# A change to a kernel

A Trainium2 kernel in raw Bass for eight cores. Each change is traced through the code before it is run; then its result is given, and at the end why.

## The inputs

From the reference program:

~~~python
D_MODEL = 1024
BATCH = 8
SEQ = 2048
DEPTH = 1
GRID_W = 64
NA_HEADS = 8
NA_HEAD_DIM = 64
NA_WIN_ROWS = 8
NA_WIN_COLS = 16
DIFF_HEADS = 4
DIFF_QK_DIM = 64
DIFF_V_DIM = 2 * DIFF_QK_DIM
Q_BLOCK = 128
MEM_TOKENS = 256
MEM_HEADS = 4
MEM_HEAD_DIM = 128
D_FF = 2816
N_BRANCH = 3
NORM_EPS = 1e-6
NA_WIDTH = NA_HEADS * NA_HEAD_DIM
DIFF_QK_WIDTH = DIFF_HEADS * 2 * DIFF_QK_DIM
DIFF_V_WIDTH = DIFF_HEADS * DIFF_V_DIM
MEM_WIDTH = MEM_HEADS * MEM_HEAD_DIM
IN_WIDTH = 3 * NA_WIDTH + 2 * DIFF_QK_WIDTH + DIFF_V_WIDTH + MEM_WIDTH
def setup_inputs(seed: int = 0) -> dict:
    key = jax.random.key(seed)
    ks = jax.random.split(key, 32)
    f32 = jnp.float32
    nrm = lambda k, shape, scale: jax.random.normal(k, shape, f32) * scale
    gain = lambda k, shape: 1.0 + 0.05 * jax.random.normal(k, shape, f32)
    L, D = DEPTH, D_MODEL
    return {
        "x": jax.random.normal(ks[0], (BATCH, SEQ, D), f32),
        "mem": jax.random.normal(ks[1], (BATCH, MEM_TOKENS, D), f32),
        "ffn1_norm": gain(ks[2], (L, D)),
        "ffn1_w_gate": nrm(ks[3], (L, D, D_FF), D ** -0.5),
        "ffn1_w_up": nrm(ks[4], (L, D, D_FF), D ** -0.5),
        "ffn1_w_down": nrm(ks[5], (L, D_FF, D), D_FF ** -0.5),
        "mix_norm": gain(ks[6], (L, D)),
        "w_in": nrm(ks[7], (L, D, IN_WIDTH), D ** -0.5),
        "na_rpb": nrm(ks[8], (L, NA_HEADS, 2 * NA_WIN_ROWS - 1, 2 * NA_WIN_COLS - 1), 0.1),
        "diff_lambda_q1": nrm(ks[9], (L, DIFF_QK_DIM), 0.1),
        "diff_lambda_k1": nrm(ks[10], (L, DIFF_QK_DIM), 0.1),
        "diff_lambda_q2": nrm(ks[11], (L, DIFF_QK_DIM), 0.1),
        "diff_lambda_k2": nrm(ks[12], (L, DIFF_QK_DIM), 0.1),
        "diff_subln": gain(ks[13], (L, DIFF_V_DIM)),
        "mem_norm": gain(ks[14], (L, D)),
        "w_mem_kv": nrm(ks[15], (L, D, 2 * MEM_WIDTH), D ** -0.5),
        "w_gate": nrm(ks[16], (L, D, N_BRANCH * D), D ** -0.5),
        "b_gate": nrm(ks[17], (L, N_BRANCH * D), 0.01),
        "w_br_na": nrm(ks[18], (L, NA_WIDTH, D), NA_WIDTH ** -0.5),
        "w_br_diff": nrm(ks[19], (L, DIFF_V_WIDTH, D), DIFF_V_WIDTH ** -0.5),
        "w_br_mem": nrm(ks[20], (L, MEM_WIDTH, D), MEM_WIDTH ** -0.5),
        "w_out": nrm(ks[21], (L, D, D), D ** -0.5),
        "ffn2_norm": gain(ks[22], (L, D)),
        "ffn2_w_gate": nrm(ks[23], (L, D, D_FF), D ** -0.5),
        "ffn2_w_up": nrm(ks[24], (L, D, D_FF), D ** -0.5),
        "ffn2_w_down": nrm(ks[25], (L, D_FF, D), D_FF ** -0.5),
        "final_norm": gain(ks[26], (D,)),
    }
~~~

## The kernel

This version passes the check below. Parts that the changes do not touch are left out, as marked.

~~~python
import contextlib
import numpy as np
import concourse.bass as bass
import concourse.mybir as mybir
from concourse.bass_utils import run_bass_kernel_spmd
F32 = mybir.dt.float32
BF16 = mybir.dt.bfloat16
AF = mybir.ActivationFunctionType
ALU = mybir.AluOpType
S = 2048
D = 1024
NT = 16
KD = 8
# ... lines 14 to 16 left out
LAM_INIT = 0.2
SLOPES = [2.0 ** (-8.0 * (i + 1) / 4) for i in range(4)]
# ... lines 19 to 22 left out
SEMS = (
    ["xa0", "xa1", "xa2", "xa3", "x1", "x2", "x3", "par", "mwq", "ident", "mem", "wkv0", "wkv1", "nab", "wout", "gfin",
     "wsl0", "wsl1", "wm0", "wm1", "out0", "out1", "out2", "out3", "eps", "setup"]
    + [f"n{s}_{k}" for s in (1, 2, 3, 4) for k in ("ss", "ln", "rstd", "hb", "tr", "hT", "ob")]
# ... lines 27 to 37 stand in the diff
        return [(kt, 5 + 4 * t + kt) for kt in range(4)]
    if t >= 14:
        return [(kt, 13 + 4 * (t - 14) + (kt - 12)) for kt in range(12, 16)]
    return [(kt, kt - t + 2) for kt in range(t - 2, t + 3)]
# ... lines 42 to 47 left out
def build_nab(rpb):
    out = np.empty((8, 21, 128, 128), np.float32)
    idx = np.arange(128)
    for v, (t, kt) in enumerate(na_variant_reps()):
        qr = 2 * t + idx // 64
# ... lines 53 to 76 left out
def build_nc():
    nc = bass.Bass("TRN2", target_bir_lowering=False)
    def din(name, shape):
        return nc.dram_tensor(name, list(shape), F32, kind="ExternalInput").ap()
# ... lines 81 to 86 left out
    wgate_d = din("w_gate", [D, 3072])
    wbr_d = [din("w_br_mem", [512, D]), din("w_br_na", [512, D]), din("w_br_diff", [512, D])]
    wout_d = din("w_out", [D, D])
    NPAR = 441
# ... lines 91 to 94 left out
    qaug_d = din("qaug", [2, 4, 512])
    corr_d = din("corr", [128, 4, 128])
# ... lines 97 to 99 left out
    hT = nc.alloc_sbuf_tensor("hT", [128, KD, S], BF16)
    par = nc.alloc_sbuf_tensor("par", [128, NPAR], F32)
    identb = nc.alloc_sbuf_tensor("identb", [128, 128], BF16)
    stat = nc.alloc_sbuf_tensor("stat", [128, 64], F32)
    epsb = nc.alloc_sbuf_tensor("epsb", [128, 1], F32)
    RB = 110592
    R = nc.alloc_sbuf_tensor("R", [128, RB // 4], F32)
    def rv(off, nbytes, dt, pat=None, **kw):
        assert off % 4 == 0 and nbytes % 4 == 0 and off + nbytes <= RB
        v = R[:, off // 4:(off + nbytes) // 4]
        if dt is not F32:
            v = v.bitcast(dt)
        if pat:
            v = v.rearrange(pat, **kw)
        return v
    banks = [nc.alloc_psum_tensor("B%d" % i, [128, 512], F32) for i in range(3)]
    pairs = [nc.alloc_psum_tensor("P%d" % i, [128, 1024], F32) for i in range(2)]
    last_bank = nc.alloc_psum_tensor("B7", [128, 512], F32)
    def bk(i):
        if 3 <= i <= 6:
            return pairs[(i - 3) // 2][:, 512 * ((i - 3) % 2):512 * ((i - 3) % 2) + 512]
        return last_bank[:, :] if i == 7 else banks[i][:, :]
    def bkb(i):
        return bk(i).bitcast(BF16)
    def kpn(w2d):
        return w2d.rearrange("(k p) n -> p k n", p=128)
# ... lines 126 to 129 left out
    sublnc = stat[:, 37:38]
# ... lines 131 to 145 left out
    oT = rv(32768, 16384, BF16, "p (k n) -> p k n", k=4)
    junk_m = rv(86144, 2048, BF16)
    SB = 55296
    qT = rv(SB, 4096, BF16)
    nq = [rv(49152 + i * 8192, 4096, BF16) for i in range(2)]
    nk = [rv(53248 + i * 8192, 4096, BF16) for i in range(2)]
    notok = [rv(65536 + i * 256, 256, BF16) for i in range(8)]
    nw = [rv(67712 + i * 2048, 2048, BF16, "p (k n) -> p k n", k=KD) for i in range(3)]
    nE = [[rv(73856 + i * 2560 + hh * 1280, 1280, BF16) for hh in range(2)] for i in range(2)]
    nv = [rv(80000 + i * 4224, 4160, BF16, "p (t h c) -> p t h c", t=NT, h=2) for i in range(2)]
    nb = [rv(88448 + i * 10752, 10752, BF16) for i in range(2)]
    nbt = [b.rearrange("p (h v q) -> p h v q", h=2, v=21) for b in nb]
    wsl = [[rv(SB + 12416 + s * 6144 + i * 2048, 2048, BF16, "p (k n) -> p k n", k=KD) for i in range(3)]
# ... lines 159 to 168 left out
    wkvs = [rv(off, 8192, BF16, "p (k n) -> p k n", k=KD) for off in (40960, 32768)]
    wmq = [rv(24576 + h * 2048, 2048, BF16, "p (k n) -> p k n", k=KD) for h in range(4)]
    mv = rv(65536, 2112, BF16, "p (t h c) -> p t h c", t=2, h=4)
    mq = [rv(49152 + h * 4096, 4096, BF16) for h in range(4)]
# ... lines 173 to 191 stand in the diff
    with contextlib.ExitStack() as es:
        sm = {n: es.enter_context(nc.semaphore(n)) for n in SEMS}
        block = es.enter_context(nc.Block())
# ... lines 195 to 199 left out
        def inverse_root(e, s, t0, nt, nth):
            e.activation(out=tmps[t0 // 4][:, t0 % 4:t0 % 4 + nt], in_=ss[:, t0:t0 + nt], func=AF.Ln, scale=1.0 / D,
                         bias=epsb[:, 0:1])._wait_ge(sm[f"n{s}_ss"], t0 + nt).then_inc(sm[f"n{s}_ln"], 1)
# ... lines 203 to 248 left out
        def dve_norm_tile(e, s, t, gcol):
            e.tensor_tensor(
# ... lines 251 to 253 left out
                op=ALU.mult)._wait_ge(sm[f"n{s}_tr"], t + 1).then_inc(sm[f"n{s}_hT"], 1)
# ... lines 255 to 263 left out
        def pool_ffn_pair(e, s, wg_d, wu_d, pi):
            sl = pi % 3
            if pi >= 3:
                e.wait_ge(sm[f"f{s}_up"], pair_done(pi - 3))
            e.dma_start(out=wgs[s][sl], in_=kpn(wg_d[:, pi * 256:(pi + 1) * 256])).then_inc(sm[f"f{s}_w{sl}"], 16)
            e.dma_start(out=wus[s][sl], in_=kpn(wu_d[:, pi * 256:(pi + 1) * 256])).then_inc(sm[f"f{s}_w{sl}"], 16)
        def pool_ffn_down(e, s, wd_d, gi):
# ... lines 271 to 274 left out
            elif s == 2:
                e.wait_ge(sm["wo_p"], 32)
# ... lines 277 to 284 left out
        def pe_ffn(e, s):
            for gi, grp in enumerate(GROUPS):
                ncg, c0, u0 = 2 * len(grp), 2 * grp[0], units_before(gi)
                for i, (cl, n) in enumerate(ffn_units(gi)):
                    u = u0 + i
                    pi, cc = grp[cl // 2], cl % 2
                    sl = pi % 3
                    pg, pu = bk(u % 2), bk(2 + u % 2)
                    if n == 0 and cc == 0:
                        e.wait_ge(sm[f"f{s}_w{sl}"], 32 * (pi // 3 + 1))
                    if u == 0 and s == 2:
                        e.wait_ge(sm["wo_x"], 32)
# ... lines 297 to 379 left out
        def act_mem_norm(e, i):
# ... lines 381 to 387 left out
            if i == 2:
                e.activation(out=tmps[0][:, 0:2], in_=ssm, func=AF.Ln, scale=1.0 / D,
                             bias=epsb[:, 0:1])._wait_ge(sm["m_ss"], 2).then_inc(sm["m_ln"], 1)
# ... lines 391 to 425 left out
        def pool_memkv(e):
# ... lines 427 to 429 left out
            for h in range(4):
                c0 = O_MQ + h * 128
                e.dma_start(out=wmq[h], in_=kpn(win_d[:, c0:c0 + 128])).then_inc(sm["mwq"], 16)
            e.wait_ge(sm["f1_up"], pair_done(10))
            e.dma_start(out=wkvs[1], in_=kpn(wkv_d[:, 512:1024])).then_inc(sm["wkv1"], 16)
# ... lines 435 to 462 left out
        def pe_mem(e):
            def project(i):
                h, n = i // 4, i % 4
                for k in range(KD):
                    ins = e.matmul(bk(2 if i in (1, 3) else 7), lhsT=wmq[h][:, k, :], rhs=hT[:, k, n * 512:(n + 1) * 512],
                                   start=(k == 0), stop=(k == KD - 1))
                    if k == 0 and i >= 2:
                        ins._wait_ge(sm["m_q"], i - 1 if i < 4 else i)
                ins.then_inc(sm["m_qp"], 1)
# ... lines 472 to 492 left out
            def turned(i):
                if i:
                    e.wait_ge(sm["m_oT"], i)
                for j in range(4):
                    ins = e.transpose(out=bkb(2)[:, j * 128:(j + 1) * 128], in_=mo[i % 2][:, j, :],
                                      identity=identb[:])
                    if j == 0:
                        ins._wait_ge(sm["m_on"], 2 * i + 2)
                ins.then_inc(sm["m_ot"], 1)
# ... lines 502 to 530 left out
        def dve_mem(e):
            def turned(i):
                e.tensor_copy(out=oT[:, i // 4, (i % 4) * 512:(i % 4 + 1) * 512], in_=bkb(2)[:, 0:512]
                              )._wait_ge(sm["m_ot"], i + 1).then_inc(sm["m_oT"], 1)
            for i in range(16):
# ... lines 536 to 549 left out
                if i:
                    turned(i - 1)
            turned(15)
        def pool_merge(e, b, c):
            sl = c % 2
# ... lines 555 to 569 stand in the diff
                ins.then_inc(sm["g_gp"], 1)
# ... lines 571 to 577 stand in the diff
                ins.then_inc(sm["g_yp"], 1)
            gate(0)
            for i in range(32):
                if i + 1 < 32:
                    gate(i + 1)
                if i == 0:
                    branch_ready()
                output(i)
        def act_merge(e, b):
            for i in range(32):
# ... lines 588 to 590 left out
                e.activation(out=sigs[b][i % 2], in_=bk(3 + i % 3), func=AF.Sigmoid, bias=par[:, bcol:bcol + 1]
                             )._wait_ge(sm["g_gp"], 32 * b + i + 1).then_inc(sm["g_sig"], 1)
        def dve_merge(e, b):
            for i in range(32):
                c, n = i // 4, i % 4
                mslice = mergedT[:, c, n * 512:(n + 1) * 512]
                e.wait_ge(sm["g_yp"], 32 * b + i + 1)
                e.tensor_tensor(out=tts[b][i % 2] if b else mslice, in0=bk(i % 3), in1=sigs[b][i % 2], op=ALU.mult
                                )._wait_ge(sm["g_sig"], 32 * b + i + 1).then_inc(sm["g_y"], 1)
# ... lines 600 to 623 stand in the diff
                e.wait_ge(sm["a_mul"], 32 * (hp - 1))
# ... lines 625 to 669 stand in the diff
                kt0, _, w = window(i)
# ... lines 671 to 677 stand in the diff
                        ins = e.matmul(bk(i % 2)[:, hh * 65:(hh + 1) * 65], lhsT=nE[i % 2][hh][:, c * 128:(c + 1) * 128],
                                       rhs=nv[hp % 2][:, kt0 + c, hh, :], start=(hh == 0 and c == 0), stop=(c == w - 1),
                                       skip_group_check=True)
# ... lines 681 to 708 stand in the diff
                w = window(i)[2]
                for hh in range(2):
                    if hh == 0:
# ... lines 712 to 740 stand in the diff
                if i % 16 == 0 and hh == 0:
                    e.wait_ge(sm["a_bias"], 8 * (hp + 1))
                E = nE[i % 2][hh][:, 0:128 * w]
                e.tensor_tensor(out=E, in0=E, in1=nbt[hp % 2][:, hh, v0:v0 + w, :].rearrange("p v q -> p (v q)"), op=ALU.mult
                                )._wait_ge(sm["a_exp"], 2 * i + hh + 1).then_inc(sm["a_mul"], 1)
            def normed(i):
                o2 = bk(i % 2)[:, 0:130].rearrange("p (h c) -> p h c", h=2)
                rc = stat[:, 44 + 2 * (i % 2):46 + 2 * (i % 2)]
                if i >= 2:
# ... lines 750 to 774 stand in the diff
                    JOB[kind, blk] = nj
                    nj += 1
        JOB["T", 16] = nj
        def load_df_w(e, h):
            li = 8 + h
            if h >= 2:
                e.wait_ge(sm["d_job"], JOB["q", 4 * h - 6] + 1)
            for i, c0 in enumerate((O_DQ, O_DK, O_DV)):
                e.dma_start(out=wsl[li % 2][i], in_=kpn(win_d[:, c0 + h * 128:c0 + (h + 1) * 128])
                            ).then_inc(sm[f"wsl{li % 2}"], 16)
        def load_df_aug(e, h):
            if h >= 2:
# ... lines 787 to 803 stand in the diff
        def pe_df(e):
            def q_mm(bank, blk, k):
                return e.matmul(bank, lhsT=wsl[(blk // 4) % 2][0][:, k, :],
                                rhs=hT[:, k, (blk % 4) * 512:(blk % 4 + 1) * 512], start=(k == 0), stop=(k == KD - 1))
            def k_mm(bank, h, n, k):
                return e.matmul(bank, lhsT=wsl[h % 2][1][:, k, :], rhs=hT[:, k, n * 512:(n + 1) * 512],
                                start=(k == 0), stop=(k == KD - 1))
            def v_mm(bank, h, g, tt, k):
# ... lines 812 to 836 stand in the diff
                if kt == 0:
                    e.wait_ge(sm["d_qr"], blk + 1)
                    if n == 0:
                        e.wait_ge(sm[f"d_aug{h % 2}"], 32 * (h // 2 + 1))
# ... lines 841 to 847 stand in the diff
                    ql, qr = dq[blk % 2][m]
                    if kt // 4 != n:
                        ins = e.matmul(ps, lhsT=kk, rhs=ql if kt // 4 < n else qr, start=True, stop=True)
                    else:
                        c = 128 * jj
                        if jj:
                            e.matmul(ps[:, 0:c], lhsT=kk, rhs=qr[:, 0:c], start=True, stop=True)
                        e.matmul(ps[:, c:512], lhsT=kk, rhs=ql[:, c:512], start=True, stop=False)
                        ins = e.matmul(ps[:, c:c + 128], lhsT=identb[:], rhs=corr[:, h, :], start=False, stop=True)
                ins.then_inc(sm["d_s"], 1)
            def values(U):
# ... lines 859 to 865 stand in the diff
                for a in range(8):
                    j, m = a // 2, a % 2
                    ins = e.matmul(banks[a // 3][:, (a % 3) * 129:(a % 3) * 129 + 129],
                                   lhsT=dE[U % 3][:, m * 512 + j * 128:m * 512 + j * 128 + 128],
                                   rhs=dv[h % 2][:, kt, 0:129], start=(kt == 0 and a % 3 == 0), stop=(kt == NT - 1),
# ... lines 871 to 875 left out
            def job_q(blk, ks):
                for k in ks:
                    ins = q_mm(bk(7), blk + 1, k)
                    if k == 0:
                        ins._wait_ge(sm["d_free"], JOB["q", blk])
                    if k == KD - 1:
                        ins.then_inc(sm["d_job"], 1)
            def job_k(blk, ks):
                for k in ks:
                    ins = k_mm(bk(7), blk // 4 + 1, blk % 4, k)
                    if k == 0:
                        ins._wait_ge(sm["d_free"], JOB["k", blk])
                    if k == KD - 1:
                        ins.then_inc(sm["d_job"], 1)
            def job_v(blk, halves):
                for i in halves:
                    for k in range(4 * (i % 2), 4 * (i % 2) + 4):
                        ins = v_mm(bk(7), blk // 4 + 1, blk % 4, i // 2, k)
                        if i == 0 and k == 0:
                            ins._wait_ge(sm["d_free"], JOB["v", blk])
                if 7 in halves:
                    ins.then_inc(sm["d_job"], 1)
            def job_t(blk):
                e.wait_ge(sm["d_wn"], blk)
                e.wait_ge(sm["d_free"], JOB["T", blk])
                for j in range(4):
                    ins = e.transpose(out=bkb(7)[:, j * 128:(j + 1) * 128], in_=wn[:, j * 128:(j + 1) * 128],
                                      identity=identb[:])
                ins.then_inc(sm["d_job"], 1)
            def jobs(U):
# ... lines 906 to 908 left out
                if blk < 12 and 5 <= kt <= 8:
                    if kt == 5 and blk % 4 == 0:
                        e.wait_ge(sm[f"wsl{(blk // 4 + 1) % 2}"], 48 * ((blk // 4 + 1) // 2 + 1))
                    job_v(blk, [2 * (kt - 5), 2 * (kt - 5) + 1])
                if blk < 12 and 10 <= kt <= 13:
# ... lines 914 to 920 stand in the diff
                e.wait_ge(sm["d_exp"], U + 1)
                if U + 2 < 256:
                    scores(U + 2)
                values(U)
                jobs(U)
            job_t(16)
        def act_df(e):
# ... lines 928 to 932 left out
            for U in range(256):
                blk, kt = U // 16, U % 16
                e.activation(out=dE[U % 3], in_=pairs[U % 2][:, :], func=AF.Exp,
                             bias=-SLOPES[blk // 4] * 512.0 * abs(kt // 4 - blk % 4)
                             )._wait_ge(sm["d_s"], U + 1).then_inc(sm["d_exp"], 1)
# ... lines 938 to 951 stand in the diff
                e.tensor_copy(out=dk[h % 2][0][0:64, c], in_=bank[0:64, :])._wait_ge(sm["d_job"], job + 1)
                e.tensor_copy(out=dk[h % 2][1][64:128, c], in_=bank[64:128, :]).then_inc(sm["d_free"], 1)
            def free_v(bank, h, g, job):
                e.tensor_copy(out=dv[h % 2][:, 4 * g:4 * g + 4, 0:128], in_=bank.rearrange("p (t c) -> p t c", t=4)
                              )._wait_ge(sm["d_job"], job + 1).then_inc(sm["d_free"], 1)
            def free_q(bank, blk, job):
                for m in range(2):
                    r = slice(64 * m, 64 * m + 64)
                    ins = e.tensor_scalar(out=dq[blk % 2][m][0][r, :], in0=bank[r, :], scalar1=0.125, scalar2=None,
                                          op0=ALU.mult)
                    if m == 0:
                        ins._wait_ge(sm["d_job"], job + 1)
                ins.then_inc(sm["d_free"], 1)
                for m in range(2):
                    r = slice(64 * m, 64 * m + 64)
                    ins = e.tensor_copy(out=dq[blk % 2][m][1][r, :], in_=dq[blk % 2][m][0][r, :]
                                        )._wait_ge(sm["d_free"], job + 1)
                ins.then_inc(sm["d_qr"], 1)
# ... lines 970 to 987 left out
            def normed(blk):
                e.tensor_tensor(out=wn.rearrange("p (j c) -> p j c", j=4), in0=dA[:, :, 0, 0:128],
                                in1=drs.unsqueeze(2).to_broadcast([128, 4, 128]), op=ALU.mult
                                )._wait_ge(sm["d_rs"], blk).then_inc(sm["d_wn"], 1)
            def free_t(blk):
# ... lines 993 to 1008 stand in the diff
                if blk < 15:
                    free_q(bk(7), blk + 1, JOB["q", blk])
                if blk < 12:
                    free_v(bk(7), blk // 4 + 1, blk % 4, JOB["v", blk])
# ... lines 1013 to 1029 left out
        def dve_final(e, t):
# ... lines 1031 to 1034 left out
            e.scalar_tensor_tensor(out=outb[t % 4], in0=xs[:, t, :], scalar=rstd[:, t:t + 1], in1=gfin,
                                   op0=ALU.mult, op1=ALU.mult)._wait_ge(sm["n4_rstd"], t + 1).then_inc(sm["n4_ob"], 1)
        def pe_out(e):
            e.wait_ge(sm["wout"], 16)
            for i in range(32):
                t, j = i // 2, i % 2
                if i >= 4:
                    e.wait_ge(sm["wo_x"], i - 3)
                elif i == 0:
                    e.wait_ge(sm["g_sig"], 96)
# ... lines 1045 to 1052 left out
                ins.then_inc(sm["wo_p"], 1)
                if j and t >= 4:
                    pe_norm_tile(e, 3, t - 4)
        def dve_out(e):
            for i in range(32):
                t, j = i // 2, i % 2
                xt = xs[:, t, j * 512:(j + 1) * 512]
                e.tensor_tensor(out=xt, in0=bk(4 + i % 4) if i % 4 < 2 else bk(i % 4 - 2), in1=xt, op=ALU.add
                                )._wait_ge(sm["wo_p"], i + 1).then_inc(sm["wo_x"], 1)
                if j and t >= 4:
                    dve_norm_tile(e, 3, t - 4, 16)
        def pe(e):
            e.wait_ge(sm["ident"], 16)
            for t in range(4):
                pe_norm_tile(e, 1, t)
            pe_ffn(e, 1)
            pe_memkv(e)
# ... lines 1070 to 1076 stand in the diff
            pe_ffn(e, 2)
        def act(e):
            e.wait_ge(sm["eps"], 1)
            act_norm_first(e)
# ... lines 1081 to 1090 left out
            for t in range(NT):
                act_norm_tile(e, 3, t, lambda t: e.wait_ge(sm["wo_x"], 2 * t + 2))
            act_ffn(e, 2)
            act_final(e)
        def dve(e):
            e.memset(epsb[:], EPS).then_inc(sm["eps"], 1)
            e.wait_ge(sm["par"], 16)
# ... lines 1098 to 1100 left out
            for t in range(12, 16):
                dve_norm_tile(e, 2, t, 8)
            dve_memkv(e)
# ... lines 1104 to 1110 stand in the diff
            dve_out(e)
            dve_ffn(e, 2)
            for t in range(13, 16):
                dve_final(e, t)
        def pool(e):
            e.dma_start(out=identb[:], in_=ident_d[:, :]).then_inc(sm["ident"], 16)
# ... lines 1117 to 1124 left out
                if c == 3:
                    load_na_bias(e, 1)
            for hp in range(1, 4):
# ... lines 1128 to 1144 stand in the diff
            pool_merge(e, 2, 1)
            e.wait_ge(sm["d_job"], JOB["T", 16] + 1)
            e.dma_start(out=wout, in_=kpn(wout_d[:, :])).then_inc(sm["wout"], 16)
# ... lines 1148 to 1150 left out
        def sp(e):
            e.dma_start(out=par[:], in_=par_d[:, :]).then_inc(sm["par"], 16)
# ... lines 1153 to 1160 left out
            e.wait_ge(sm["wo_p"], 32)
# ... lines 1162 to 1174 left out
def kernel(x, mem, ffn1_norm, ffn1_w_gate, ffn1_w_up, ffn1_w_down, mix_norm, w_in, na_rpb,
# ... lines 1176 to 1183 left out
    par = np.concatenate([
# ... lines 1185 to 1187 left out
    par = np.ascontiguousarray(par, dtype=np.float32)
# ... lines 1189 to 1209 left out
~~~

## The check

Each version is built for the chip and then run in the instruction-level simulator with its race detector on. The run must end, and the outputs must be finite and agree with the reference within bounds. A version can fail by a data race, a semaphore race, a deadlock, NaN or inf, wrong values, a read of memory that it has not written, or a refusal by the build. The simulator fills memory that was never written with NaN and refuses most reads of bytes that still belong to an earlier tile.

## Change 1, to the kernel above

~~~diff
--- before.py
+++ after.py
@@ -27,11 +27,11 @@
     + [f"f{s}_{k}" for s in (1, 2) for k in ("w0", "w1", "w2", "wd0", "wd1", "gate", "up", "silu", "glu", "down", "x")]
     + [f"m_{k}" for k in ("ss", "ln", "rstd", "nb", "tr", "nT", "k", "mk", "vp", "mv", "one",
                           "qp", "q", "s", "exp", "pv", "rc", "on", "ot", "oT")]
-    + [f"a_{k}" for k in ("w0", "w1", "w2", "one", "job", "free", "bias", "s", "exp", "mul", "pv", "rc", "on")]
-    + [f"d_{k}" for k in ("zero", "one", "con", "aug0", "aug1", "job", "free", "qr", "s", "exp", "acc", "raw", "rc", "w",
+    + [f"a_{k}" for k in ("w0", "w1", "w2", "one", "job", "free", "bias", "s", "exp", "mul", "pv", "rc", "on", "oT")]
+    + [f"d_{k}" for k in ("zero", "zero0", "con", "con1", "aug0", "aug1", "job", "free", "qr", "s", "exp", "acc", "raw", "rc", "w",
                           "ms", "ln", "rs", "wn", "oT")]
     + [f"g_{k}" for k in ("yp", "gp", "sig", "y", "m")]
-    + ["lam", "lamx", "wo_p", "wo_x"]
+    + ["subln", "lam", "lamx", "wo_p", "wo_x"]
 )
 def na_key_tiles(t):
     if t <= 1:
@@ -173,19 +173,22 @@
     mE = [rv(80000 + i * 2048, 2048, BF16) for i in range(2)]
     mo = [rv(85120 + i * 1024, 1024, BF16, "p (j c) -> p j c", j=4) for i in range(2)]
     mrc = [stat[:, 4 * i:4 * i + 4] for i in range(2)]
-    wbrs = [rv(49152 + i * 1024, 1024, BF16, "p (k n) -> p k n", k=4) for i in range(2)]
-    wgts = [rv(51200 + i * 2048, 2048, BF16, "p (k n) -> p k n", k=KD) for i in range(2)]
+    wmo = [49152, 92544, 49152]
+    wbrs = [[rv(o + i * 1024, 1024, BF16, "p (k n) -> p k n", k=4) for i in range(2)] for o in wmo]
+    wgts = [[rv(o + 2048 + i * 2048, 2048, BF16, "p (k n) -> p k n", k=KD) for i in range(2)] for o in wmo]
     sigs = [[rv(off + i * 2048, 2048, F32) for i in range(2)] for off in (55296, 55296, 71680)]
     tts = [[rv(off + i * 2048, 2048, F32) for i in range(2)] for off in (59392, 59392, 75776)]
     dk = [[rv(49152 + (2 * b + m) * 4096, 4096, BF16) for m in range(2)] for b in range(2)]
     wn = rv(65536, 1024, BF16)
     corr = rv(66560, 1024, BF16, "p (h q) -> p h q", h=4)
     dv = [rv(80000 + b * 4224, 4224, BF16, "p (t c) -> p t c", t=NT) for b in range(2)]
-    dE = [rv(off, 2048, BF16) for off in (88448, 90496, 106912)]
-    dq = [[[rv(92544 + ((b * 2 + m) * 2 + v) * 1024, 1024, BF16) for v in range(2)] for m in range(2)] for b in range(2)]
-    dAf = rv(100736, 4128, F32)
+    dqo = [88448, 98688]
+    dqa = [rv(o, 4096, BF16) for o in dqo]
+    dq = [[[rv(o + (2 * m + v) * 1024, 1024, BF16) for v in range(2)] for m in range(2)] for o in dqo]
+    dE = [rv(92544 + i * 2048, 2048, BF16) for i in range(3)]
+    dAf = rv(102784, 4128, F32)
     dA = dAf.rearrange("p (j m c) -> p j m c", j=4, m=2)
-    dsq = rv(104864, 2048, F32, "p (j c) -> p j c", j=4)
+    dsq = rv(106912, 2048, F32, "p (j c) -> p j c", j=4)
     drc = stat[:, 0:8].rearrange("p (j m) -> p j m", j=4)
     dms, dln, drs = stat[:, 8:12], stat[:, 12:16], stat[:, 16:20]
     wout = rv(SB, 16384, BF16, "p (k n) -> p k n", k=KD)
@@ -555,15 +558,15 @@
             if c >= 2:
                 e.wait_ge(sm["g_yp"], 32 * b + 4 * (c - 1))
             g0 = GIDX[b] * 1024 + c * 128
-            e.dma_start(out=wgts[sl], in_=kpn(wgate_d[:, g0:g0 + 128])).then_inc(sm[f"wm{sl}"], 16)
-            e.dma_start(out=wbrs[sl], in_=kpn(wbr_d[b][:, c * 128:(c + 1) * 128])).then_inc(sm[f"wm{sl}"], 16)
+            e.dma_start(out=wgts[b][sl], in_=kpn(wgate_d[:, g0:g0 + 128])).then_inc(sm[f"wm{sl}"], 16)
+            e.dma_start(out=wbrs[b][sl], in_=kpn(wbr_d[b][:, c * 128:(c + 1) * 128])).then_inc(sm[f"wm{sl}"], 16)
         def pe_merge(e, b, branch_ready):
             def gate(i):
                 c, n = i // 4, i % 4
                 if n == 0:
                     e.wait_ge(sm[f"wm{c % 2}"], 32 * (4 * b + c // 2 + 1))
                 for k in range(KD):
-                    ins = e.matmul(bk(3 + i % 3), lhsT=wgts[c % 2][:, k, :], rhs=hT[:, k, n * 512:(n + 1) * 512],
+                    ins = e.matmul(bk(3 + i % 3), lhsT=wgts[b][c % 2][:, k, :], rhs=hT[:, k, n * 512:(n + 1) * 512],
                                    start=(k == 0), stop=(k == KD - 1))
                     if k == 0 and i >= 3:
                         ins._wait_ge(sm["g_sig"], 32 * b + i - 2)
@@ -571,7 +574,7 @@
             def output(i):
                 c, n = i // 4, i % 4
                 for k in range(4):
-                    ins = e.matmul(bk(i % 3), lhsT=wbrs[c % 2][:, k, :], rhs=oT[:, k, n * 512:(n + 1) * 512],
+                    ins = e.matmul(bk(i % 3), lhsT=wbrs[b][c % 2][:, k, :], rhs=oT[:, k, n * 512:(n + 1) * 512],
                                    start=(k == 0), stop=(k == 3))
                     if k == 0 and i >= 3:
                         ins._wait_ge(sm["g_y"], 32 * b + i - 2)
@@ -600,24 +603,18 @@
                 if b:
                     e.tensor_tensor(out=mslice, in0=tts[b][i % 2], in1=mslice, op=ALU.add
                                     )._wait_ge(sm["g_y"], 32 * b + i + 1).then_inc(sm["g_m"], 1)
-        NAJ = {("p", 0, i): i for i in range(12)}
-        NAT = {}
-        for i in range(64):
-            hp, t = i // 16, i % 16
-            if t % 4 != 1 and hp < 3:
-                NAT[i] = ("p", hp + 1, t - (t + 2) // 4)
-            elif t % 4 == 1 and i > 1:
-                NAT[i] = ("T", (i - 5) // 4, 0)
-            if i in NAT:
-                NAJ[NAT[i]] = len(NAJ)
-        NAJ["T", 15, 0] = len(NAJ)
+        def pieces(i):
+            t = i % 16
+            if i < 48:
+                return [(12 + i // 16 * 12 + c // 8, c % 8) for c in range(6 * t, 6 * t + 6)]
+            return [(48 + c // 8, c % 8) for c in range(9 * t // 2, 9 * (t + 1) // 2)]
         def window(i):
             kts = na_key_tiles(i % 16)
             return kts[0][0], kts[0][1], len(kts)
         def load_na_w(e, hp):
             for i, c0 in enumerate((O_NQ, O_NK, O_NV)):
                 if hp:
-                    e.wait_ge(sm["a_job"], NAJ["p", hp - 1, 4 * i + 3] + 1)
+                    e.wait_ge(sm["a_job"], 12 * (hp - 1) + 4 * i + 4)
                 e.dma_start(out=nw[i], in_=kpn(win_d[:, c0 + hp * 128:c0 + (hp + 1) * 128])).then_inc(sm[f"a_w{i}"], 16)
         def load_na_bias(e, hp):
             if hp >= 2:
@@ -625,45 +622,53 @@
             e.dma_start(out=nbt[hp % 2], in_=nab_d[2 * hp:2 * hp + 2].rearrange("h v k q -> k h v q")
                         ).then_inc(sm["nab"], 16)
         def pe_na(e):
-            def bank(job):
-                return bk((7, 2)[job % 2])
-            def project(hp, p, job):
-                w, n = p // 4, p % 4
-                if n == 0:
-                    e.wait_ge(sm[f"a_w{w}"], 16 * (hp + 1))
-                if job >= 2:
-                    e.wait_ge(sm["a_free"], job - 1)
+            def piece(job, p):
+                bank = bk((7, 2)[job % 2])
+                hp, w, n = job // 12, job % 12 // 4, job % 4
+                if job < 48:
+                    wt, wsem, wcount = nw[w], f"a_w{w}", 16 * (hp + 1)
+                else:
+                    w = (1, 2, 0)[(job - 48) // 4]
+                    wt, wsem, wcount = wsl[0][w], "wsl0", 48
+                if p == 0 and n == 0:
+                    e.wait_ge(sm[wsem], wcount)
                 if w < 2:
-                    for k in range(KD):
-                        ins = e.matmul(bank(job), lhsT=nw[w][:, k, :], rhs=hT[:, k, n * 512:(n + 1) * 512],
-                                       start=(k == 0), stop=(k == KD - 1))
+                    ins = e.matmul(bank, lhsT=wt[:, p, :], rhs=hT[:, p, n * 512:(n + 1) * 512], start=(p == 0), stop=(p == 7))
+                    if p == 0 and job >= 2:
+                        ins._wait_ge(sm["a_free"], job - 1)
                 else:
-                    for tt in range(4):
-                        t = 4 * n + tt
-                        for k in range(KD):
-                            ins = e.matmul(bank(job)[:, tt * 128:(tt + 1) * 128], lhsT=hT[:, k, t * 128:(t + 1) * 128],
-                                           rhs=nw[2][:, k, :], start=(k == 0), stop=(k == KD - 1))
-                ins.then_inc(sm["a_job"], 1)
-            def turned(g, job):
-                e.wait_ge(sm["a_free"], job - 1)
-                e.wait_ge(sm["a_on"], 4 * g + 4)
+                    t = 4 * n + p // 2
+                    for k in range(4 * (p % 2), 4 * (p % 2) + 4):
+                        ins = e.matmul(bank[:, (p // 2) * 128:(p // 2 + 1) * 128], lhsT=hT[:, k, t * 128:(t + 1) * 128],
+                                       rhs=wt[:, k, :], start=(k == 0), stop=(k == KD - 1))
+                        if p == 0 and k == 0 and job >= 2:
+                            ins._wait_ge(sm["a_free"], job - 1)
+                if p == 7:
+                    ins.then_inc(sm["a_job"], 1)
+            def turned(g, bank):
                 for j in range(4):
-                    ins = e.transpose(out=bank(job).bitcast(BF16)[:, j * 128:(j + 1) * 128], in_=notok[4 * (g % 2) + j],
-                                      identity=identb[:])
-                ins.then_inc(sm["a_job"], 1)
+                    ins = e.transpose(out=bank.bitcast(BF16)[:, j * 128:(j + 1) * 128],
+                                      in_=notok[4 * (g % 2) + j], identity=identb[:])
+                    if j == 0:
+                        ins._wait_ge(sm["a_on"], 4 * g + 4)
+                return ins
             def scores(i):
                 hp, t = i // 16, i % 16
                 kt0, _, w = window(i)
                 if t == 0:
-                    e.wait_ge(sm["a_free"], NAJ["p", hp, 7] + 1)
-                if i:
-                    e.wait_ge(sm["a_exp"], 2 * i)
+                    e.wait_ge(sm["a_free"], 12 * hp + 8)
                 for c in range(w):
                     kt = kt0 + c
                     for hh in range(2):
                         r = slice(64 * hh, 64 * hh + 64)
+                        if i >= 7 and c == 4 and hh == 0:
+                            e.wait_ge(sm["a_oT"], (i - 3) // 4)
                         ins = e.matmul(pairs[hh][:, c * 128:(c + 1) * 128], lhsT=nk[hp % 2][r, kt * 128:(kt + 1) * 128],
                                        rhs=nq[hp % 2][r, t * 128:(t + 1) * 128], start=True, stop=True)
+                        if i and c == 0 and hh == 0:
+                            ins._wait_ge(sm["a_exp"], 2 * i)
+                if i % 4 == 2 and i >= 6:
+                    ins = turned(i // 4 - 1, pairs[0][:, 768:1024])
                 ins.then_inc(sm["a_s"], 1)
             def values(i):
                 hp = i // 16
@@ -671,7 +676,7 @@
                 if i >= 2:
                     e.wait_ge(sm["a_on"], i - 1)
                 if i % 16 == 0:
-                    e.wait_ge(sm["a_free"], NAJ["p", hp, 11] + 1)
+                    e.wait_ge(sm["a_free"], 12 * hp + 12)
                     e.wait_ge(sm["a_one"], 2)
                 for hh in range(2):
                     for c in range(w):
@@ -681,28 +686,28 @@
                         if c == 0:
                             ins._wait_ge(sm["a_mul"], 2 * i + hh + 1)
                 ins.then_inc(sm["a_pv"], 1)
-            for p in range(12):
-                if p == 1:
+            for job in range(12):
+                if job == 1:
                     e.wait_ge(sm["g_y"], 30)
-                project(0, p, p)
+                for p in range(8):
+                    piece(job, p)
             e.wait_ge(sm["g_sig"], 32)
             scores(0)
             for i in range(64):
                 if i < 63:
                     scores(i + 1)
-                if i in NAT:
-                    kind, a, p = NAT[i]
-                    if kind == "p":
-                        project(a, p, NAJ[NAT[i]])
-                    else:
-                        turned(a, NAJ[NAT[i]])
+                for job, p in pieces(i):
+                    piece(job, p)
                 values(i)
-            turned(15, NAJ["T", 15, 0])
+            e.wait_ge(sm["a_free"], 56)
+            turned(15, bk(2)[:, 0:256]).then_inc(sm["a_s"], 1)
         def act_na(e):
             def bias(hp, c0, c1):
                 if c0 == 0:
                     e.wait_ge(sm["nab"], 16 * (hp + 1))
                 e.activation(out=nb[hp % 2][:, c0:c1], in_=nb[hp % 2][:, c0:c1], func=AF.Exp).then_inc(sm["a_bias"], 1)
+            def turned(g, bank):
+                e.activation(out=oT[:, g // 4, (g % 4) * 512:(g % 4 + 1) * 512], in_=bank.bitcast(BF16), func=AF.Copy).then_inc(sm["a_oT"], 1)
             for c in range(8):
                 bias(0, 672 * c, 672 * c + 672)
             for i in range(64):
@@ -712,29 +717,61 @@
                         e.wait_ge(sm["a_s"], i + 1)
                     e.activation(out=nE[i % 2][hh][:, 0:128 * w], in_=pairs[hh][:, 0:128 * w], func=AF.Exp
                                  ).then_inc(sm["a_exp"], 1)
+                if i % 4 == 2 and i >= 6:
+                    turned(i // 4 - 1, pairs[0][:, 768:1024])
                 if i < 48 and i % 16 >= 8:
                     c = i % 16 - 8
                     bias(i // 16 + 1, 672 * c, 672 * c + 672)
+            e.wait_ge(sm["a_s"], 65)
+            turned(15, bk(2)[:, 0:256])
         def dve_na(e):
-            def bank(job):
-                return bk((7, 2)[job % 2])
-            def free(kind, hp, p):
-                job = NAJ[kind, hp, p]
-                if kind == "T":
-                    e.tensor_copy(out=oT[:, hp // 4, (hp % 4) * 512:(hp % 4 + 1) * 512],
-                                  in_=bank(job).bitcast(BF16)[:, 0:512]
+            def free(job):
+                bank = bk((7, 2)[job % 2])
+                hp, w, n = job // 12, job % 12 // 4, job % 4
+                c = slice(n * 512, (n + 1) * 512)
+                if job >= 48:
+                    free_diff(bank, job)
+                elif w == 0:
+                    e.tensor_scalar(out=nq[hp % 2][:, c], in0=bank, scalar1=0.125, scalar2=None, op0=ALU.mult
+                                    )._wait_ge(sm["a_job"], job + 1).then_inc(sm["a_free"], 1)
+                elif w == 1:
+                    e.tensor_copy(out=nk[hp % 2][:, c], in_=bank)._wait_ge(sm["a_job"], job + 1).then_inc(sm["a_free"], 1)
+                else:
+                    e.tensor_copy(out=nv[hp % 2][:, 4 * n:4 * n + 4, :, 0:64],
+                                  in_=bank.rearrange("p (t h c) -> p t h c", t=4, h=2)
                                   )._wait_ge(sm["a_job"], job + 1).then_inc(sm["a_free"], 1)
-                elif p < 4:
-                    e.tensor_scalar(out=nq[hp % 2][:, p * 512:(p + 1) * 512], in0=bank(job), scalar1=0.125, scalar2=None,
-                                    op0=ALU.mult)._wait_ge(sm["a_job"], job + 1).then_inc(sm["a_free"], 1)
-                elif p < 8:
-                    e.tensor_copy(out=nk[hp % 2][:, (p - 4) * 512:(p - 3) * 512], in_=bank(job)
+            def zero_diff(step):
+                if step == 0:
+                    e.wait_ge(sm["a_mul"], 96)
+                    e.memset(dqa[0], 0.0).then_inc(sm["d_zero0"], 1)
+                    e.memset(dv[0][:, :, 128:129], 1.0).then_inc(sm["d_zero0"], 1)
+                if step == 1:
+                    e.memset(dk[0][0][64:128, :], 0.0).then_inc(sm["d_zero0"], 1)
+                if step == 2:
+                    e.memset(dk[0][1][0:64, :], 0.0).then_inc(sm["d_zero0"], 1)
+            def free_diff(bank, job):
+                w, n = (job - 48) // 4, job % 4
+                c = slice(n * 512, (n + 1) * 512)
+                if job == 52:
+                    e.wait_ge(sm["d_zero0"], 4)
+                if w == 0:
+                    e.tensor_copy(out=dk[0][0][0:64, c], in_=bank[0:64, :])._wait_ge(sm["a_job"], job + 1)
+                    e.tensor_copy(out=dk[0][1][64:128, c], in_=bank[64:128, :]).then_inc(sm["a_free"], 1)
+                elif w == 1:
+                    e.tensor_copy(out=dv[0][:, 4 * n:4 * n + 4, 0:128], in_=bank.rearrange("p (t c) -> p t c", t=4)
                                   )._wait_ge(sm["a_job"], job + 1).then_inc(sm["a_free"], 1)
                 else:
-                    g = p - 8
-                    e.tensor_copy(out=nv[hp % 2][:, 4 * g:4 * g + 4, :, 0:64],
-                                  in_=bank(job).rearrange("p (t h c) -> p t h c", t=4, h=2)
-                                  )._wait_ge(sm["a_job"], job + 1).then_inc(sm["a_free"], 1)
+                    for m in range(2):
+                        r = slice(64 * m, 64 * m + 64)
+                        ins = e.tensor_scalar(out=dq[0][m][0][r, :], in0=bank[r, :], scalar1=0.125, scalar2=None,
+                                              op0=ALU.mult)
+                        if m == 0:
+                            ins._wait_ge(sm["a_job"], job + 1)
+                    ins.then_inc(sm["a_free"], 1)
+                    for m in range(2):
+                        r = slice(64 * m, 64 * m + 64)
+                        ins = e.tensor_copy(out=dq[0][m][1][r, :], in_=dq[0][m][0][r, :])._wait_ge(sm["a_free"], job + 1)
+                    ins.then_inc(sm["d_qr"], 1)
             def weighted(i, hh):
                 hp = i // 16
                 _, v0, w = window(i)
@@ -750,25 +787,27 @@
                     e.wait_ge(sm["a_on"], i - 1)
                 e.reciprocal(out=rc, in_=o2[:, :, 64])._wait_ge(sm["a_pv"], i + 1).then_inc(sm["a_rc"], 1)
                 if i >= 8:
-                    e.wait_ge(sm["a_job"], NAJ["T", i // 4 - 2, 0] + 1)
+                    e.wait_ge(sm["a_s"], 4 * (i // 4 - 2) + 7)
                 e.tensor_tensor(out=notok[i % 8].rearrange("p (h c) -> p h c", h=2), in0=o2[:, :, 0:64],
                                 in1=rc.unsqueeze(2).to_broadcast([128, 2, 64]), op=ALU.mult
                                 )._wait_ge(sm["a_rc"], i + 1).then_inc(sm["a_on"], 1)
             e.wait_ge(sm["g_y"], 32)
             for b in range(2):
                 e.memset(nv[b][:, :, :, 64:65], 1.0).then_inc(sm["a_one"], 1)
-            for p in range(12):
-                free("p", 0, p)
+            for job in range(12):
+                free(job)
             for i in range(65):
                 if i < 64:
                     weighted(i, 0)
                     weighted(i, 1)
                 if i:
+                    for job, p in pieces(i - 1):
+                        if p == 7:
+                            free(job)
                     normed(i - 1)
-                    if i - 1 in NAT:
-                        free(*NAT[i - 1])
-            free("T", 15, 0)
-        JOB, nj = {}, 9
+                    if i >= 48:
+                        zero_diff(i - 48)
+        JOB, nj = {}, 0
         for blk in range(16):
             for kind in ("q", "v", "k", "T"):
                 if (kind == "q" and blk < 15) or (kind in ("v", "k") and blk < 12) or (kind == "T" and blk):
@@ -787,17 +826,12 @@
                 e.wait_ge(sm["d_acc"], 12 * (h - 1))
             e.dma_start(out=dk[h % 2][0][64:68, :], in_=kaug_d[h]).then_inc(sm[f"d_aug{h % 2}"], 16)
             e.dma_start(out=dk[h % 2][1][0:4, :], in_=kaug_d[h]).then_inc(sm[f"d_aug{h % 2}"], 16)
-        def load_df_con(e):
-            e.dma_start(out=corr, in_=corr_d).then_inc(sm["d_con"], 16)
-            e.wait_ge(sm["d_zero"], 2)
-            for b in range(2):
-                for v in range(2):
-                    e.dma_start(out=dq[b][0][v][64:68, :], in_=qaug_d[v]).then_inc(sm["d_con"], 16)
-                    e.dma_start(out=dq[b][1][v][0:4, :], in_=qaug_d[v]).then_inc(sm["d_con"], 16)
+        def load_df_con(e, b):
+            for v in range(2):
+                e.dma_start(out=dq[b][0][v][64:68, :], in_=qaug_d[v]).then_inc(sm[f"d_con{b or ''}"], 16)
+                e.dma_start(out=dq[b][1][v][0:4, :], in_=qaug_d[v]).then_inc(sm[f"d_con{b or ''}"], 16)
+            load_df_aug(e, b)
         def pool_df(e):
-            e.wait_ge(sm["d_zero"], 6)
-            load_df_aug(e, 0)
-            load_df_aug(e, 1)
             for h in range(2, 4):
                 load_df_w(e, h)
                 load_df_aug(e, h)
@@ -812,25 +846,6 @@
                 t = 4 * g + tt
                 return e.matmul(bank[:, tt * 128:(tt + 1) * 128], lhsT=hT[:, k, t * 128:(t + 1) * 128],
                                 rhs=wsl[h % 2][2][:, k, :], start=(k == 0), stop=(k == KD - 1))
-            def first_head():
-                e.wait_ge(sm["wsl0"], 48)
-                e.wait_ge(sm["g_sig"], 64)
-                for n in range(4):
-                    for k in range(KD):
-                        ins = k_mm(bk(3 + n), 0, n, k)
-                    ins.then_inc(sm["d_job"], 1)
-                for g in range(4):
-                    for tt in range(4):
-                        for k in range(KD):
-                            ins = v_mm(bk(3 + (4 + g) % 5), 0, g, tt, k)
-                            if g and tt == 0 and k == 0:
-                                ins._wait_ge(sm["d_free"], g)
-                    ins.then_inc(sm["d_job"], 1)
-                for k in range(KD):
-                    ins = q_mm(bk(6), 0, k)
-                    if k == 0:
-                        ins._wait_ge(sm["d_free"], 4)
-                ins.then_inc(sm["d_job"], 1)
             def scores(U):
                 blk, kt = U // 16, U % 16
                 h, n, jj = blk // 4, blk % 4, kt % 4
@@ -841,7 +856,11 @@
                         if h:
                             e.wait_ge(sm["d_free"], JOB["k", blk - 1] + 1)
                 if U == 0:
-                    e.wait_ge(sm["d_con"], 144)
+                    e.wait_ge(sm["d_con"], 80)
+                    e.wait_ge(sm["a_free"], 57)
+                    e.wait_ge(sm["g_sig"], 64)
+                if U == 16:
+                    e.wait_ge(sm["d_con1"], 64)
                 for m in range(2):
                     ps = pairs[U % 2][:, 512 * m:512 * m + 512]
                     kk = dk[h % 2][m][:, kt * 128:(kt + 1) * 128]
@@ -859,7 +878,6 @@
                 blk, kt = U // 16, U % 16
                 h = blk // 4
                 if U == 0:
-                    e.wait_ge(sm["d_one"], 2)
                     e.wait_ge(sm["g_y"], 64)
                 if kt == 0 and blk % 4 == 0 and h:
                     e.wait_ge(sm["d_free"], JOB["v", blk - 1] + 1)
@@ -914,7 +932,6 @@
                     job_k(blk, [2 * (kt - 10), 2 * (kt - 10) + 1])
                 if blk and kt == 15:
                     job_t(blk)
-            first_head()
             scores(0)
             scores(1)
             for U in range(256):
@@ -938,14 +955,6 @@
                 if blk and kt == 6:
                     block_end(blk)
             block_end(16)
-        def dve_df_con(e):
-            e.wait_ge(sm["a_mul"], 128)
-            e.wait_ge(sm["lam"], 5)
-            e.memset(rv(92544, 8192, BF16), 0.0).then_inc(sm["d_zero"], 1)
-            e.tensor_scalar(out=sublnc, in0=par[:, 440:441], scalar1=1.0 - LAM_INIT, scalar2=None, op0=ALU.mult
-                            ).then_inc(sm["d_zero"], 1)
-            for b in range(2):
-                e.memset(dv[b][:, :, 128:129], 1.0).then_inc(sm["d_one"], 1)
         def dve_df(e):
             def free_k(bank, h, n, job):
                 c = slice(n * 512, (n + 1) * 512)
@@ -993,16 +1002,16 @@
                 h, n = (blk - 1) // 4, (blk - 1) % 4
                 e.tensor_scalar(out=oT[:, h, n * 512:(n + 1) * 512], in0=bkb(7)[:, 0:512], scalar1=sublnc, scalar2=None,
                                 op0=ALU.mult)._wait_ge(sm["d_job"], JOB["T", blk] + 1).then_inc(sm["d_free"], 1)
-            e.wait_ge(sm["g_yp"], 64)
+            e.tensor_scalar(out=sublnc, in0=par[:, 440:441], scalar1=1.0 - LAM_INIT, scalar2=None, op0=ALU.mult
+                            ).then_inc(sm["subln"], 1)
+            e.memset(dqa[1], 0.0).then_inc(sm["d_zero"], 1)
+            e.memset(dv[1][:, :, 128:129], 1.0).then_inc(sm["d_zero"], 1)
             e.wait_ge(sm["g_m"], 32)
-            for b in range(2):
-                e.memset(dk[b][0][64:128, :], 0.0).then_inc(sm["d_zero"], 1)
-                e.memset(dk[b][1][0:64, :], 0.0).then_inc(sm["d_zero"], 1)
-            for n in range(4):
-                free_k(bk(3 + n), 0, n, n)
-            for g in range(4):
-                free_v(bk(3 + (4 + g) % 5), 0, g, 4 + g)
-            free_q(bk(6), 0, 8)
+            e.memset(dk[1][0][64:128, :], 0.0).then_inc(sm["d_zero"], 1)
+            e.memset(dk[1][1][0:64, :], 0.0).then_inc(sm["d_zero"], 1)
+            e.wait_ge(sm["lam"], 5)
+            e.wait_ge(sm["d_zero"], 4)
+            e.wait_ge(sm["subln"], 1)
             for blk in range(16):
                 if blk:
                     block_end(blk)
@@ -1070,7 +1079,7 @@
             pe_mem(e)
             pe_merge(e, 0, lambda: e.wait_ge(sm["m_oT"], 16))
             pe_na(e)
-            pe_merge(e, 1, lambda: e.wait_ge(sm["a_free"], NAJ["T", 15, 0] + 1))
+            pe_merge(e, 1, lambda: e.wait_ge(sm["a_oT"], 16))
             pe_df(e)
             pe_merge(e, 2, lambda: e.wait_ge(sm["d_free"], JOB["T", 16] + 1))
             pe_out(e)
@@ -1104,7 +1113,6 @@
             dve_mem(e)
             dve_merge(e, 0)
             dve_na(e)
-            dve_df_con(e)
             dve_merge(e, 1)
             dve_df(e)
             dve_merge(e, 2)
@@ -1128,17 +1136,21 @@
                 load_na_w(e, hp)
                 if hp >= 2:
                     load_na_bias(e, hp)
-            e.wait_ge(sm["a_s"], 48)
+            e.wait_ge(sm["a_job"], 48)
+            load_df_w(e, 0)
+            e.wait_ge(sm["a_pv"], 48)
+            e.wait_ge(sm["a_mul"], 96)
             pool_merge(e, 1, 0)
             pool_merge(e, 1, 1)
-            e.wait_ge(sm["a_job"], NAJ["p", 3, 11] + 1)
-            load_df_w(e, 0)
+            e.wait_ge(sm["d_zero0"], 4)
+            load_df_con(e, 0)
+            e.wait_ge(sm["g_gp"], 33)
+            e.dma_start(out=corr, in_=corr_d).then_inc(sm["d_con"], 16)
+            load_df_w(e, 1)
             for c in range(2, KD):
                 pool_merge(e, 1, c)
-                if c == 2:
-                    load_df_con(e)
-                if c == 4:
-                    load_df_w(e, 1)
+            e.wait_ge(sm["d_zero"], 4)
+            load_df_con(e, 1)
             pool_df(e)
             e.wait_ge(sm["d_acc"], 36)
             pool_merge(e, 2, 0)
~~~

### Trace

1. Hunks in order.
- SEMS: adds a_oT, d_zero0, d_con1, subln; drops a "one" from the d list.
- Layout: per-branch wbrs/wgts, with branch 1 at 92544; dq, dE, dAf and dsq move; sigs, tts, dk and dv stay.
- Merge: wgts[b], wbrs[b] in pool and PE.
- NA jobs: NAJ/NAT become pieces(i), jobs 12..56; jobs 48..56 are head 0 of the diff branch.
- PE NA: turned moves to pairs[0][:, 768:1024], the last one to bk(2).
- ACT NA: turned copies to oT.
- DVE NA: free, zero_diff, free_diff.
- JOB starts at 0; load_df_con is per buffer; first_head and dve_df_con are removed.
- Pool's main sequence is reordered; PE's changes only the wait of merge 1, and DVE's drops dve_df_con.

2. Semaphores. The list sums to 26+28+22+20+14+20+5+5 = 140, below the 256 that the Trainium skill gives. No printed line still uses `d_one`.

3. Pieces. For i<48 there are 6 pieces a trip: trip 0 gives job 12 pieces 0..5, and trip 15 ends at cell 95, job 23. For i≥48, trip 48 gives cells 0..3, trip 49 gives 4..8, trip 63 gives 67..71, so the jobs end at 56. Job 48 waits `wsl0` 48, and `load_df_w(e, 0)` follows `a_job` 48, which the PE reaches in trip 47. No cycle. wsl0 at 67712..73856 lies on nw, whose last read is job 47, so the wait covers it.

4. Does the transposed bank stall or collide? scores(6) transposes group 0 after a_on 4, which needs values(3), issued before. ACT's exp for i=6 waits a_s 7, incremented by the last transpose. scores(7) writes its c=4 block, in the same bank, only after a_oT (7-3)//4 = 1. At i=18 the wait is 3, met by the copies at i=6, 10 and 14. The last group makes a_s 65, matching `e.wait_ge(sm["a_s"], 65)`, and a_oT ends at 16. bk(2) held job 55, freed by a_free 56. notok reuse at i=8 waits a_s 7, which is scores(6). All of this closes.

5. Zeroing. Step 0 waits a_mul 96, so nb0 and the hp=2 scores are done; dqa[0] is 88448..92544, inside nb0 (88448..99200). dv[0] at 80000 is nv[0]; normed(47), already passed, waited a_pv 48. Job 52 waits d_zero0 4, reached in step 2 at trip 50. Job 52 finishes its pieces later than trip 50, so DVE does not wait on a later instruction of its own.

6. Merge weights of branch 1: 92544..98688, inside nb0, loaded after a_mul 96. dE has the same bytes, but ACT writes it only after d_s, which the PE raises after its last merge matmul, and MATMULs complete in program order. dAf is 102784..106912 and dsq ends at 108960, below RB = 110592. dqa[1] is cleared after the DVE's normed(63), which waited a_pv 64, so nb1's readers are past. No fault.

7. Diff constants. d_con: four DMAs in load_df_con(0) plus corr give 80, as scores(0) waits; d_con1 reaches 64. corr at 66560 lies on notok, and its load follows g_gp 33, after turned(15). wsl1 at 73856 lies on nE, covered by the same wait.

8. Does dk[0] survive merge 1? The old code cleared and filled dk after `e.wait_ge(sm["g_m"], 32)`. Now free_diff fills it in trips 50 onward, before dve_merge(e, 1). dk[0][0] is 49152..53248 and dk[0][1] is 53248..57344. The line `sigs = [[rv(off + i * 2048, 2048, F32) ... for off in (55296, 55296, 71680)]` is unchanged, so sigs[1][0] is 55296..57344. That is exactly columns 1024..2047 of dk[0][1], on all partitions. Moving wbrs/wgts away from 49152 freed dk[0][0] but left this half shared.

9. Following it. act_merge(1) at even i writes `sigs[b][i % 2]` over those columns. The keys of jobs 50 and 51, the zeros of step 2 and the augmentation rows are replaced by sigmoid bits. No later printed line refills head 0. Scores for kt = 8..15, m = 1, blocks 0..3 then read those bits as bf16: wrong values on every schedule that reaches them.

10. Are the two writes ordered? The DVE's key writes are: the PE waits a_free 56 before turned(15), ahead of gate(0), and ACT waits g_gp 33. The DMA in load_df_aug(0) is not: `dk[h % 2][1][0:4, :]` covers partitions 0..3 of 53248..57344 and raises only d_aug0. Pool issues it after d_zero0 4. ACT's first write of sigs[1][0] waits on g_gp 33, whose gate(0) waits on wm0. That merge load is issued before the aug DMA and has another semaphore. The only printed wait on d_aug0 is in PE scores, after merge 1. Lines 588 to 590 of act_merge are left out; the visible waits give no order. The Trainium skill, on DMA, says only the full completion semaphore shows that data has landed, so neither Pool order nor elapsed trips help. ACT's write and the DVE's reads of sigs[1][0] therefore race with the DMA.

11. Remaining places. load_df_con(1) waits d_zero 4, after g_m 32, so dk[1] is clear of sigs and tts. gate(1) writes bk(4) after ACT's copy of group 14, since values(63) needs a_mul 128 and hence the later exps. Output 2 in bk(2) follows a_oT 16. scores(0) waits g_sig 64 and values(0) waits g_y 64.

12. Weighing. One overlap, 55296..57344, has two consequences: an unordered DMA write against ACT's write at the start of merge 1, and wrong head-0 keys read later. The race is met first, and a detector working from ordering should report it even if the DMA lands early. Wrong values are the fallback if it reports only accesses that overlap in time. The forecast is a data race.

Verdict before the run: it fails with a data race (chance of passing: 4 in 100).

### Result

The version failed with a data race.

~~~text
RaceCondition: Single-core race (core 0)
WRITE(R) without proper synchronization with prior op WRITE(R) that updates d_aug0 to 32, but this WRITE only waited on d_aug0 >= 0. The prior op is SDMA packets on SWDGE queue 0 (qPoolDynamic) engines 0,1,2,3 (#77 on engine 0).
Prior Instruction I-17095 :  PL DMACopy out=[dt.bfloat16@R_set+26624:[[55296, 4], [1, 2048]]] in=[dt.float32@kaug_set:[[2048, 4], [1, 2048]]] queue=qPoolDynamic mode=Copy oob_is_err=True cce_op=AluOpType.bypass single_packet=False ant_dge_precooked=False  update:S[d_aug0]+=16
Current Instruction I-14179 : ACT Activation wait:S[g_gp]>=33 out=[dt.float32@R_set+13824:[[27648, 128], [1, 512]]] in=[dt.float32@P0_set:[[1024, 128], [1, 512]], dt.float32@par_set+32:[[441, 128], [1, 1]], 1, 0] func=ActivationFunctionType.Sigmoid  update:S[g_sig]++1
~~~

## Trying a fix

Step 10 found this fault. `d_aug0` 32 is the second `load_df_aug` DMA, `dk[0][1][0:4, :]` from byte 53248 (26624 bf16); the sigmoid waiting for `g_gp` 33 writes `sigs[1][0]` at 55296 (13824 words). Branch 1's buffers must leave `dk[0]`, which also saves its keys.

~~~diff
--- before.py
+++ after.py
@@ -177,6 +177,6 @@
     wbrs = [[rv(o + i * 1024, 1024, BF16, "p (k n) -> p k n", k=4) for i in range(2)] for o in wmo]
     wgts = [[rv(o + 2048 + i * 2048, 2048, BF16, "p (k n) -> p k n", k=KD) for i in range(2)] for o in wmo]
-    sigs = [[rv(off + i * 2048, 2048, F32) for i in range(2)] for off in (55296, 55296, 71680)]
-    tts = [[rv(off + i * 2048, 2048, F32) for i in range(2)] for off in (59392, 59392, 75776)]
+    sigs = [[rv(off + i * 2048, 2048, F32) for i in range(2)] for off in (55296, 57344, 71680)]
+    tts = [[rv(off + i * 2048, 2048, F32) for i in range(2)] for off in (59392, 61440, 75776)]
     dk = [[rv(49152 + (2 * b + m) * 4096, 4096, BF16) for m in range(2)] for b in range(2)]
     wn = rv(65536, 1024, BF16)
~~~

Branch 1's `sigs` and `tts` now fill 57344..65536, exactly `dk[1]`. Its old contents, `nq[1]` and `nk[1]`, are last read before gate 0; `dk[1]` is cleared after `g_m` 32. `notok` starts at 65536 and stays clear. Both the race and the lost head-0 keys go, with no count or total changed. The remaining risk is another ordering fault in the rebuilt start of the diff branch, hidden until now; the printed waits show none, so a pass is likely. Chance of passing: 84 in 100.

The patched version passed the check.

The run confirms that moving `sigs[1]` and `tts[1]` into the bytes of `dk[1]` removes the race and that the outputs agree; it was not run on a chip. The patch cures the fault: head 0's keys are still filled before merge 1, no wait is added and no part of the change is given up.

## Why change 1 failed

The layout decides the case: scratch that a merge writes may share bytes with `dk` only if those bytes of `dk` are filled after the merge's last use of the scratch, or are read for the last time before the merge first writes it. Both the two byte ranges and the place of the fill have to be checked.

In the kernel before the change, the same overlap was safe: `dk` was cleared after `g_m` 32, and the augmentation load waited for `d_zero` 6.

A chip would be harmed: the code lets sigmoids overwrite head-0 keys whichever write lands first.

The trace in hindsight. Steps 8 to 10 decided it and hold. The message shows that the write waited only for `d_aug0` >= 0, which settles the doubt that step 10 left about the unprinted lines of `act_merge`. The failing run stopped at the race, so it did not show the wrong values of step 9; they follow from the code, and the patched version lacks them because its `sigs[1]` does not overlap `dk[0]`. Recounts agree: 140 semaphores, jobs ending at 56, `d_con` 80, `a_s` 65.

To carry over. When a buffer is filled earlier than before, list every scratch view that shares its bytes and is still used between the new fill point and the old one; then move those views to other bytes, or keep the fill after their last use. A completion wait on the DMA alone would order the two writes, but the scratch would still overwrite the data.
